# A change to a kernel

A Trainium2 kernel in raw Bass. Each change is traced through the code before it is run; then its result is given, and at the end why.

## The inputs

From the reference program:

~~~python
D_MODEL = 1024
BATCH = 1
SEQ = 256
DEPTH = 1
DEC_BATCH = 8
DEC_SEQ = 1
PAST_LEN = 2048
PAGE_SIZE = 128
N_MEM = 256
SSM_HEADS = 16
SSM_HEAD_DIM = 64
SSM_INNER = SSM_HEADS * SSM_HEAD_DIM
SSM_STATE = 128
SSM_GROUPS = 4
SSM_CONV = 4
SSM_CONV_DIM = SSM_INNER + 2 * SSM_GROUPS * SSM_STATE
SSD_CHUNK = 128
SC_WIDTH = D_MODEL
SC_CONV = 3
IN_PROJ_DIM = SSM_INNER + SSM_CONV_DIM + SSM_HEADS + 3 * SC_WIDTH + 2 * D_MODEL
XA_HEADS = 4
XA_HEAD_DIM = D_MODEL // XA_HEADS
N_EXPERTS = 32
TOP_K = 4
D_FF = D_MODEL
SWIGLU_LIMIT = 7.0
SWIGLU_ALPHA = 1.702
MOE_BLOCK = 128
EPS = 1e-6
kernel_name = 'hybrid_ssd_shortconv_memxattn_moe_step'
~~~

The reference program's inputs, by name, type and shape:

~~~text
x_prompt: float32 [1, 256, 1024]
x_sample: float32 [8, 1, 1024]
mem_prompt: float32 [1, 256, 1024]
state_ssm: float32 [1, 8, 16, 64, 128]
state_mamba_conv: float32 [1, 8, 3, 2048]
state_short_conv: float32 [1, 8, 2, 1024]
cache_mem_k: float32 [1, 8, 256, 4, 256]
cache_mem_v: float32 [1, 8, 256, 4, 256]
norm_mix: float32 [1, 1024]
w_in: float32 [1, 1024, 8208]
w_mconv: float32 [1, 4, 2048]
b_mconv: float32 [1, 2048]
dt_bias: float32 [1, 16]
a_log: float32 [1, 16]
d_skip: float32 [1, 16]
norm_ssm: float32 [1, 1024]
w_sconv: float32 [1, 3, 1024]
w_out: float32 [1, 1024, 1024]
norm_xattn: float32 [1, 1024]
norm_mem: float32 [1, 1024]
w_xq: float32 [1, 1024, 1024]
w_xk: float32 [1, 1024, 1024]
w_xv: float32 [1, 1024, 1024]
w_xo: float32 [1, 1024, 1024]
norm_moe: float32 [1, 1024]
w_router: float32 [1, 1024, 32]
b_router: float32 [1, 32]
w_gate_up: float32 [1, 32, 1024, 2048]
b_gate_up: float32 [1, 32, 2048]
w_down: float32 [1, 32, 1024, 1024]
b_down: float32 [1, 32, 1024]
norm_final: float32 [1024]
~~~

## The kernel

This version passes the check below. Parts that the changes do not touch are left out, as marked.

~~~python
from contextlib import ExitStack
import concourse.bass as bass
from concourse import mybir
F32 = mybir.dt.float32
I32 = mybir.dt.int32
ALU = mybir.AluOpType
ACT = mybir.ActivationFunctionType
AX = mybir.AxisListType
P = 128
D = 1024
KB = D // P
TP, TS = 256, 8
T = TP + TS
TILES = [(0, 128), (128, 128), (256, 8)]
TILES_P = [(0, 128), (1, 128)]
H, HD, NST, G = 16, 64, 128, 4
CONV = 2048
XB = CONV // P
NM, XH = 256, 4
E, CAP, LIMIT, ALPHA = 32, 64, 7.0, 1.702
PAIRS, MAXP = E // 2, -(-T // CAP)
SLOTS, CW = 4, 512
EPS = 1e-6
A_, D_ = "act", "dve"
PLAN = [("xT", 8, A_), ("par0", 1, A_), ("rbc", 1, D_), ("xb", 4, A_), ("memT", 2, A_),
        ("xb", 1, A_), ("memT", 2, A_), ("xb", 1, A_), ("dt", 1, D_), ("par1", 1, A_), ("xb", 2, A_),
        ("mbc", 1, D_), ("xb", 1, A_), ("mst", 1, A_), ("xb", 1, A_), ("sst", 1, A_), ("xb", 1, A_), ("dtt", 1, D_),
        ("xb", 3, A_), ("acum", 1, D_), ("xb", 2, A_)]
PLAN += [("cc", 4, A_), ("cv", 2, D_), ("xs0", 1, D_), ("cv", 1, D_), ("xs0", 1, D_), ("cv", 1, D_),
         ("btok0", 1, A_), ("cc", 1, A_), ("xs1", 1, D_), ("cc", 1, A_), ("xs1", 1, D_), ("cc", 1, A_),
         ("btok1", 1, A_), ("cc", 1, A_), ("cv", 4, D_)]
def ssd_step(n):
    jobs = [("sc", 1, D_)] if n < 2 * G else []
    return jobs + ([("y", 1, D_)] if n >= 2 else [])
STEP_AT = {("cb", 2): 0, ("cb", 3): 1, ("cb", 5): 2, ("cb", 7): 3, ("z", 0): 4, ("z", 2): 5, ("z", 3): 6,
           ("z", 5): 7, ("z", 6): 8, ("z", 7): 9}
for _j in range(8):
    PLAN += [("cb", 1, D_)]
    if _j < 2:
        PLAN += [("sin", 1, A_)]
    PLAN += ssd_step(STEP_AT["cb", _j]) if ("cb", _j) in STEP_AT else []
for _j in range(8):
    PLAN += [("z", 1, A_)]
    PLAN += ssd_step(STEP_AT["z", _j]) if ("z", _j) in STEP_AT else []
PLAN += [("fin", 2, A_), ("dec", 1, D_), ("brow", 2, A_)]
for _j in range(4):
    PLAN += [("ga", 2, A_), ("kp", 1, A_)]
for _j in range(8):
    PLAN += [("gb", 1, A_)]
    if _j >= 4:
        PLAN += [("gn", 1, A_)]
PLAN += [("kT", 4, A_), ("vp", 2, A_), ("wo", 8, D_), ("q", 2, D_), ("h1ss", 1, A_), ("q", 3, D_), ("qr", 1, A_), ("att", 1, A_),
         ("qb", 2, D_), ("q", 1, D_), ("att", 1, A_), ("qb", 2, D_), ("q", 1, D_), ("qb", 2, D_), ("q", 1, D_),
         ("qb", 2, D_), ("pT", 2, A_), ("qr", 1, A_), ("att", 2, A_), ("qb", 2, D_), ("o", 1, A_), ("qb", 2, D_), ("vp", 1, A_),
         ("qb", 2, D_), ("o", 1, A_), ("qb", 2, D_), ("vp", 1, A_), ("sT", 1, D_), ("pT", 2, A_), ("o", 2, A_),
# ... lines 56 to 63 stand in the diff
        JOB[_n, _seen.get(_n, 0)] = len(WHO)
        NAMES.append((_n, _seen.get(_n, 0)))
        _seen[_n] = _seen.get(_n, 0) + 1
        BANK.append(_banks[0][_i % len(_banks[0])] if _banks else len(WHO) % 8)
        PREV.append(_last.get(BANK[-1]))
        _last[BANK[-1]] = len(WHO)
# ... lines 70 to 86 left out
def build(nc, a, outs):
    with ExitStack() as ctx:
        def sb(name, shape, dt=F32):
            return ctx.enter_context(nc.sbuf_tensor(name, shape, dt))
        def sem(name):
            return ctx.enter_context(nc.semaphore(name))
        bank = [ctx.enter_context(nc.psum_tensor(f"bank{i}", [P, 512], F32)) for i in range(8)]
        ring = sb("ring", [P, SLOTS, 8, CW])
        wide = sb("wide", [P, 64 * T + KB * NM])
        projT = wide[:, 0:64 * T].rearrange("p (a b) -> p a b", b=T)
# ... lines 97 to 101 left out
        gmoe = sb("gmoe", [P, 4, 2])
        id4 = sb("id4", [P, E])
# ... lines 104 to 107 left out
        ident, ones, uinc, ustr = (sb(n, [P, P]) for n in ("ident", "ones", "uinc", "ustr"))
# ... lines 109 to 117 left out
        small = sb("small", [P, 320])
        rinv = sb("rinv", [P, T])
# ... lines 120 to 125 left out
        kept_x = kept[:, 0:176].rearrange("p (b n) -> p b n", b=XB)
        kept_cv = kept[:, 176:256].rearrange("p (b n) -> p b n", b=KB)
        R0, Z, GA, SCC, SCV, SCB, GB = 0, 16, 24, 32, 40, 48, 56
# ... lines 129 to 137 left out
        mstate = projT[0:24, GB:GB + 8, 0:256]
        sstate = projT[0:16, GA:GA + 4, 0:256]
        r0 = region(R0, 16)
# ... lines 141 to 147 left out
        gbr = region(GB, 8)
# ... lines 149 to 152 left out
        yT = projT[:, SCB:SCB + 8, :]
        u = projT[:, SCV:SCV + 8, :]
# ... lines 155 to 162 left out
        gbs = projT[:, GB:GB + 8, :]
# ... lines 164 to 167 left out
        qT = projT[:, Z:Z + 8, :]
        oT = projT[:, GA:GA + 8, :]
        pr = region(SCC, 8)[:, 0:2048].rearrange("p (t h m) -> p t h m", t=2, h=4)
        pT = region(SCV, 8)[:, 0:2048].rearrange("p (h m t) -> p h m t", h=4, m=2)
        sqh = projT[:, GB:GB + 8, :]
        junk = gbr[:, 0:256]
        scs = gbr[:, 256:320]
        sPT = gbr[:, 320:384].rearrange("p (m c) -> p m c", m=2)
# ... lines 176 to 182 stand in the diff
            at[0] += n
            return moe[:, at[0] - n:at[0]]
        xtok = cut(3 * D).rearrange("p (t n) -> p t n", t=3)
        acc = cut(3 * D).rearrange("p (t n) -> p t n", t=3)
        selT = cut(3 * P).rearrange("p (t n) -> p t n", t=3)
        selG = cut(3 * P).rearrange("p (t n) -> p t n", t=3)
        xg = cut(KB * P).rearrange("p (k n) -> p k n", k=KB)
        gT = cut(T)
        onehot = cut(2 * P).rearrange("p (u n) -> p u n", u=2)
        mrows, srows = [xtok[64:75, 2, :], xtok[96:107, 2, :]], moe[0:10, at[0] + 4096:at[0] + 5120]
        first_acts = moe[:, at[0]:at[0] + 4096]
        gate, up, sig = (cut(D).rearrange("p (h n) -> p h n", h=2) for _ in range(3))
        actT = cut(KB * P).rearrange("p (k n) -> p k n", k=KB)
        ytok = cut(D)
        rkp = cut(3 * (MAXP + 1) * E).rearrange("p (t n) -> p t n", t=3)
        gts = cut(3 * E).rearrange("p (t n) -> p t n", t=3)
        lg = cut(3 * E).rearrange("p (t n) -> p t n", t=3)
        msk = cut(3 * E).rearrange("p (t n) -> p t n", t=3)
        eqm = cut(3 * E).rearrange("p (t n) -> p t n", t=3)
        cum = cut(3 * E).rearrange("p (t n) -> p t n", t=3)
        zer = cut(E)
# ... lines 204 to 209 stand in the diff
        MW, MB_, SW, NSSM, NMIX, NXA, NMEM, NMOE, NFIN = 0, 64, 80, 104, 112, 120, 128, 136, 144
        bank_filled, act_emptied, dve_emptied = sem("bank_filled"), sem("act_emptied"), sem("dve_emptied")
        act_step, dve_step, pool_step = sem("act_step"), sem("dve_step"), sem("pool_step")
        slot_full = [sem(f"slot_full{i}") for i in range(6)]
        moe_full = [sem(f"moe_full{i}") for i in range(9)]
# ... lines 215 to 222 left out
        names = ("consts_set", "ones_set", "x_summed", "x_root", "x_rms", "x_normed", "mem_summed", "mem_root", "mem_rms",
                 "mem_normed", "dsk_in", "dt_abs", "dt_exp", "dt_one", "dt_log", "a_exp", "dt_ready", "convolved", "conv_silu",
                 "cv_ready", "u_ready", "acum_read", "decay_out", "decay_used", "dw_exp", "xdte_ready", "seg_ready", "dcy_ready", "m_ready",
                 "ce_ready", "dec_ready", "state_new", "state_read", "z_silu", "gated", "u_squared",
                 "a_ready", "merged_ready", "h_squared", "h1_summed", "xn_ready",
                 "att_max", "probs_ready", "s_exp", "s_probs",
# ... lines 229 to 235 stand in the diff
        def filled(eng, name, k=0):
            i = JOB[name, k]
            eng.wait_ge(bank_filled, i + 1)
            return bank[BANK[i]]
        def emptied(eng, name, k=0):
            i = JOB[name, k]
            eng.wait_ge(act_emptied if WHO[i] == A_ else dve_emptied, emptied_before(i + 1, WHO[i]))
        def free_bank(pe, name, k=0):
            i = JOB[name, k]
            if PREV[i] is not None:
                w = WHO[PREV[i]]
                pe.wait_ge(act_emptied if w == A_ else dve_emptied, emptied_before(PREV[i] + 1, w))
            return bank[BANK[i]]
# ... lines 249 to 254 left out
        mslot += [x.rearrange("p (k n) -> p k n", k=8) for x in (
            first_acts, tokT[:].rearrange("p s a b -> p (s a b)")[:, 0:4096], wide[:, GB * T:GB * T + 4096])]
# ... lines 257 to 282 left out
        for name, _, i, _ in WEIGHTS:
# ... lines 284 to 318 left out
        def _(sp):
# ... lines 320 to 322 left out
            def early(i):
# ... lines 324 to 340 left out
                if i == 4:
                    sp.dma_start(gmoe[:], a["norm_moe"][0].rearrange("(s p m) -> p s m", p=P, m=2)).then_inc(S["bias_in"], 16)
                    for q in range(4):
                        sp.dma_start(bgu[32 * q:32 * q + 32, :], a["b_gate_up"][0][:, q * CW:q * CW + CW])\
                            .then_inc(S["bias_in"], 16)
                    sp.dma_start(brt[:], a["b_router"][0].partition_broadcast(P)).then_inc(S["bias_in"], 16)
                    sp.dma_start(wrt[:], a["w_router"][0].rearrange("(k p) n -> p k n", p=P)).then_inc(S["bias_in"], 16)
                    sp.dma_start(gfin[:], a["norm_final"].partition_broadcast(P)).then_inc(S["gfin_in"], 16)
            for i, (name, src, where, free) in enumerate(WEIGHTS):
# ... lines 350 to 370 left out
            def first_chunk(j):
                i = FIRST_SLOT[j]
                sp.dma_start(chunk_view(i, j), moe_chunk(0, j)).then_inc(moe_full[i], 16)
            filled(sp, "so", 0)
            for q in range(4):
                sp.dma_start(bgu_crossed[32 * q:32 * q + 32, :], a["b_gate_up"][0][:, (q ^ 1) * CW:(q ^ 1) * CW + CW])\
# ... lines 377 to 387 stand in the diff
                i, j = RING[(g - AHEAD) % 8], g % 12
                sp.dma_start(chunk_view(i, j), moe_chunk(pair, j)).then_inc(moe_full[i], 16)
            for g, done_stages in zip(range(AHEAD, AHEAD + 8), (1, 2, 3, 5, 6, 7, 8, 9)):
                sp.wait_ge(S["stage_done"], done_stages)
# ... lines 392 to 394 left out
            with sp.Fori(0, n * (PAIRS // 2) + (PAIRS // 2 - 1)) as it:
                for g in range(17, 41):
                    sp.wait_ge(S["stage_done"], it * 24 + (g - 7))
                    refill(g, (it * 2 + g // 12) % PAIRS)
            for g in range(12 * PAIRS - 7, 12 * PAIRS):
                sp.wait_ge(S["stage_done"], n * (12 * PAIRS) + (g - 7))
# ... lines 401 to 406 left out
            sp.dma_start(outs[0][0, 0:P, :], acc[:, 0, :]).then_inc(S["y_out"], 16)
            for h in range(2):
                sp.wait_ge(S["y_ready"], 2 + h)
                sp.dma_start(outs[0][0, P:2 * P, 512 * h:512 * h + 512], acc[:, 1, 512 * h:512 * h + 512])\
                    .then_inc(S["y_out"], 16)
            sp.wait_ge(S["y_ready"], 4)
            sp.dma_start(outs[1].rearrange("b s n -> (b s) n"), acc[0:TS, 2, :]).then_inc(S["y_out"], 16)
            sp.wait_ge(S["y_out"], 64)
        @block.gpsimd
        def _(pool):
            st = Steps(pool, pool_step)
            pool.memset(ones[:], 1.0).then_inc(S["ones_set"], 1)
            for m in (ident, uinc, ustr):
# ... lines 420 to 422 left out
            for m, op in ((uinc, ALU.is_ge), (ustr, ALU.is_gt)):
                st(pool.affine_select(out=m[:], in_=m[:], compare_op=op, fill=0.0, base=0,
                                      pattern=[[1, P]], channel_multiplier=-1))
            pool.iota(iota[:], pattern=[[1, CAP]], base=1, channel_multiplier=0,
# ... lines 427 to 463 left out
            pool.dma_start(outs[6][0, 0].rearrange("(m p) h d -> p m (h d)", p=P), vtok).then_inc(S["v_out"], 16)
            pool.wait_ge(S["k_out"], 16)
            pool.wait_ge(S["v_out"], 16)
# ... lines 467 to 469 left out
            for i in range(2):
                cols = slice(1024 * i, 1024 * i + 1024)
                pool.dma_start(outs[3][0, 0][:, cols], mrows[i][0:3, :]).then_inc(S["mrows_out"], 16)
                pool.dma_start(outs[8][0, :, 2, cols], mrows[i][3:11, :]).then_inc(S["mrows_out"], 16)
# ... lines 474 to 480 left out
        def _(s):
            st, done = Steps(s, act_step), InOrder(act_emptied, A_)
            def copy(out, in_, scale=1.0):
                return s.activation(out, in_, ACT.Copy, scale=scale)
# ... lines 485 to 496 left out
            def root(acc, col, n, sem_):
# ... lines 498 to 517 left out
            s.activation(alog[:], alog[:], ACT.Exp).then_inc(S["a_exp"], 1)
            s.wait_ge(S["dt_abs"], 1)
            s.activation(dw[:, 1], dw[:, 1], ACT.Exp, scale=-1.0).then_inc(S["dt_exp"], 1)
# ... lines 521 to 534 left out
            copy(kept_x, projT[:, R0:R0 + XB, T - 11:T]).then_inc(S["raw_kept"], 1)
# ... lines 536 to 542 left out
            s.activation(small[:, 64:112], small[:, 64:112], ACT.Exp).then_inc(S["dw_exp"], 1)
# ... lines 544 to 584 left out
            s.activation(dec, dec, ACT.Exp).then_inc(S["dec_ready"], 1)
# ... lines 586 to 588 left out
            s.activation(projT[:, Z:Z + 8, :], projT[:, Z:Z + 8, :], ACT.Silu).then_inc(S["z_silu"], 1)
# ... lines 590 to 616 left out
            for k in range(KB):
                emptied(s, "wo", k)
                copy(xnT[:, k, :], hT[:, k, :], pcol(NXA + k)).then_inc(S["xn_ready"], 1)
# ... lines 620 to 654 left out
            s.activation(sP, sP, ACT.Exp, bias=small[0:32, 32:33], accum_out=small[0:32, 33:34]).then_inc(S["s_exp"], 1)
# ... lines 656 to 658 left out
            def copy_so(i):
                move("so", i, stok[:, i // 2, i % 2 * 512:i % 2 * 512 + 512], 512)
            def copy_sx(i):
                b = filled(s, "sx", i)
                for j in range(2):
                    h = 2 * (i % 2) + j
                    ins = copy(oT[:, 2 * h:2 * h + 2, TP + i // 2 * 4:TP + i // 2 * 4 + 4],
# ... lines 666 to 669 left out
                done(ins, "sx", i)
# ... lines 671 to 678 left out
            s.activation(small[:, 300:301], eps[:], ACT.Sqrt)
            def raw_tokens(h):
                for t, n in TILES_P:
                    move("xtok", 3 * h + t, acc[0:n, t, 512 * h:512 * h + 512], 512, n)
                if h == 0:
# ... lines 684 to 689 stand in the diff
                if k < KB - 1:
                    copy(xnT[:, k, :], hT[:, k, :], pcol(NMOE + k)).then_inc(S["hg_ready"], 1)
                if k == 4:
                    raw_tokens(0)
            b = filled(s, "rs")
            s.wait_ge(S["rr_one"], 1)
            s.activation(rr[:, 0:2], b[:, 0:2], ACT.Sqrt, bias=eps[:, 0:1], scale=1.0 / D).then_inc(S["rr_root"], 1)
# ... lines 697 to 714 stand in the diff
                    copy(xgt[:, 512 * h:512 * h + 512], bank[4 + h][:, :]).then_inc(S["xgt_ready"], 1)
            def experts(at, first=False, final=False):
                def sigmoid(e):
                    s.wait_ge(S["g_ready"], at(2, e + 1))
                    s.activation(sig[:, e, :], gate[:, e, :], ACT.Sigmoid, scale=ALPHA).then_inc(S["sig_ready"], 1)
                def copy_turned(e):
                    s.wait_ge(S["turned"], at(2, e + 1))
                    copy(actT[:, 4 * e:4 * e + 4, :], bank[2 * e][:, :].rearrange("p (k n) -> p k n", k=4))\
                        .then_inc(S["actT_ready"], 1)
                def copy_y(e):
                    s.wait_ge(S["stage_done"], at(12, 10 + 2 * e))
                    for q in range(1 if final and e else 2):
                        copy(ytok[64 * e:64 * e + 64, 512 * q:512 * q + 512], bank[6 + e][64 * q:64 * q + 64, :])\
# ... lines 728 to 734 left out
                if first:
# ... lines 736 to 738 left out
            experts(first_pair, first=True)
# ... lines 740 to 745 left out
            s.activation(small[:, 301:302], eps[:], ACT.Sqrt)
            for i, t in enumerate((0, 1, 2)):
                n = TILES[t][1]
                s.wait_ge(S["tile_done"], i + 1)
                st(s.activation(xtok[0:n, t, :], acc[0:n, t, :], ACT.Square, accum_out=rfin[0:n, t:t + 1]))
# ... lines 751 to 753 left out
        def _(v):
            st, done = Steps(v, dve_step), InOrder(dve_emptied, D_)
            def bc(x, n):
                return x.unsqueeze(2).to_broadcast([x.shape[0], x.shape[1], n])
# ... lines 758 to 882 left out
            v.wait_ge(S["raw_kept"], 1)
# ... lines 884 to 899 left out
            v.tensor_copy(kept_cv, cv[:, :, T - 10:T]).then_inc(S["cv_kept"], 1)
# ... lines 901 to 913 left out
            def ssd_step(n):
# ... lines 915 to 940 left out
                if n >= 2:
                    c, g = divmod(n - 2, G)
                    cols = slice(c * P, c * P + P)
# ... lines 944 to 965 left out
            for i in range(TS):
# ... lines 967 to 970 left out
                rows = [bcr[i % 2][:, j].unsqueeze(2).to_broadcast([P, G, 2, P]) for j in range(2)]
# ... lines 972 to 974 left out
                v.tensor_tensor(out=by_group(prod), in0=rows[1], in1=by_group(s_), op=ALU.mult).then_inc(S["state_read"], 1)
# ... lines 976 to 1022 left out
            def probabilities(hh):
                for t in range(2):
# ... lines 1025 to 1028 left out
                    v.tensor_tensor(out=p, in0=p, in1=bc(r, 256), op=ALU.mult).then_inc(S["probs_ready"], 1)
            def sample_scores(n):
# ... lines 1031 to 1041 left out
                done(ins, "qb", n)
# ... lines 1043 to 1064 left out
            for n in range(10, 16):
                sample_scores(n)
            b = filled(v, "sT")
            st(v.tensor_reduce(small[0:32, 32:33], b[0:32, 0:256], AX.X, ALU.max, negate=True))
            done(v.tensor_copy(sP, b[0:32, 0:256]), "sT")
# ... lines 1070 to 1081 stand in the diff
            for k in range(KB):
                add_to_h("xo", k)
# ... lines 1084 to 1089 stand in the diff
                        st(ins)
                    else:
                        ins.then_inc(S["sq_summed"], 1)
                if k == 5:
                    router_scratch()
            v.wait_ge(S["rr_root"], 1)
            emptied(v, "rs")
            v.reciprocal(rr[:, 0:3], rr[:, 0:3]).then_inc(S["rr_ready"], 1)
            v.wait_ge(S["rr_ready"], 1)
            for t, (_, n) in enumerate(TILES):
                b = filled(v, "rt", t)
                done(v.scalar_tensor_tensor(out=lg[0:n, t], in0=b[0:n, 0:E], scalar=rr[0:n, t:t + 1],
                                            in1=brt[0:n, :], op0=ALU.mult, op1=ALU.add), "rt", t)
            emptied(v, "rt", 2)
# ... lines 1104 to 1106 left out
            fourth = top[:, :, 3:4].to_broadcast([P, 3, E])
            v.tensor_tensor(out=eqm, in0=lg, in1=fourth, op=ALU.is_equal)
            st(v.tensor_tensor(out=msk, in0=lg, in1=fourth, op=ALU.is_gt))
            st(v.tensor_reduce(need[:, 0:3], msk, AX.X, ALU.add))
# ... lines 1111 to 1114 left out
            st(v.tensor_tensor(out=cum, in0=cum, in1=bc(need[:, 0:3], E), op=ALU.is_le))
            st(v.tensor_tensor(out=eqm, in0=eqm, in1=cum, op=ALU.mult))
            v.tensor_tensor(out=msk, in0=msk, in1=eqm, op=ALU.add).then_inc(S["mask_ready"], 1)
            v.wait_ge(S["mask_ready"], 1)
            def slots_of(x):
                return x.rearrange("p t (j c) -> p t j c", j=2)
            ranks = iota[:].unsqueeze(1).unsqueeze(1).to_broadcast([P, 3, 2, CAP])
            def ranked(dst, e0):
                return v.tensor_tensor(out=slots_of(dst), in0=ranks, op=ALU.is_equal,
                                       in1=rkp[:, :, bass.ds(e0, 2)].unsqueeze(3).to_broadcast([P, 3, 2, CAP]))
            def select(e0):
                ranked(selT, e0).then_inc(S["sel_ready"], 1)
            b = filled(v, "rank")
            for t, (_, n) in enumerate(TILES):
                ins = v.scalar_tensor_tensor(out=rkp[0:n, t, 0:E], in0=b[0:n, t * E:t * E + E], scalar=1.0,
                                             in1=msk[0:n, t], op0=ALU.add, op1=ALU.mult)
            ins = v.scalar_tensor_tensor(out=rkp[32:32 + TS, 2, 0:E], in0=b[0:TS, 2 * E:3 * E], scalar=1.0,
                                         in1=msk[0:TS, 2], op0=ALU.add, op1=ALU.mult)
            done(ins, "rank")
            emptied(v, "rank")
            v.wait_ge(S["consts_set"], 2)
# ... lines 1136 to 1154 stand in the diff
            st(v.tensor_scalar(small[0:1, 1:2], small[0:1, 0:1], float(CAP), None, ALU.is_gt))
            for p in range(2, MAXP):
                st(v.scalar_tensor_tensor(out=small[0:1, 1:2], in0=small[0:1, 0:1], scalar=float(CAP * p),
                                          in1=small[0:1, 1:2], op0=ALU.is_gt, op1=ALU.add))
            v.tensor_copy(npass[0:1, 0:1], small[0:1, 1:2]).then_inc(S["passes_ready"], 1)
# ... lines 1160 to 1173 stand in the diff
                if j == 0:
                    for h in range(2):
                        rows = slice(32 * h, 32 * h + TS)
                        ins = v.tensor_tensor(out=acc[0:TS, 2, 512 * h:512 * h + 512] if last else acc[rows, 2, 0:512],
                                              in0=bank[5 if last else 6][rows, :], in1=acc[rows, 2, 0:512], op=ALU.add)
                    return ins.then_inc(S["scat_read"], 1)
                t, h = order[j]
                dst = acc[:, t, 512 * h:512 * h + 512]
                return v.tensor_tensor(out=dst, in0=bank[j - 1 if last else 6 + j % 2][:, :], in1=dst, op=ALU.add)\
                    .then_inc(S["scat_read"], 1)
            def experts(at, pair, after, buf, first=False, final=False):
                if not final:
                    if not first:
                        v.wait_ge(S["xy_full"], at(2, 0))
                    select(at(2, 2))
                if not first:
                    v.wait_ge(S["gt_full"], at(1, 0))
                st(ranked(selG, at(2, 0)))
                v.tensor_tensor(out=slots_of(selG), in0=slots_of(selG), op=ALU.mult,
                                in1=gts[:, :, bass.ds(pair * 2, 2)].unsqueeze(3).to_broadcast([P, 3, 2, CAP]))\
                    .then_inc(S["selg_ready"], 1)
                if not final:
                    v.wait_ge(S["stage_done"], at(12, 1))
                    mark(after, 1 - buf)
                for e in range(2):
                    v.wait_ge(S["stage_done"], at(12, 4 + 4 * e))
                    v.tensor_scalar(gate[:, e, :], bank[2 * e][:, :], LIMIT, None, ALU.min).then_inc(S["g_ready"], 1)
                    st(v.tensor_scalar(up[:, e, :], bank[2 * e + 1][:, :], LIMIT, -LIMIT, ALU.min, ALU.max))
# ... lines 1202 to 1207 left out
                    if e == 0 and not first:
# ... lines 1209 to 1213 left out
                v.tensor_copy(gT, bank[4][:, 0:T]).then_inc(S["gT_ready"], 1)
# ... lines 1215 to 1223 left out
            v.wait_ge(S["stage_done"], last_pair(n)(12, 12))
            v.tensor_copy(ytok[64:128, 512:1024], bank[7][64:128, :]).then_inc(S["ytok_ready"], 1)
# ... lines 1226 to 1233 left out
            for i in range(3):
                for j in ((1, 2), (3, 4), (0,))[i]:
                    accumulate(beyond(n), j, True)
                v.wait_ge(S["scat_read"], beyond(n)(5, (-3, -1, 0)[i]))
                v.memset(small[:, 310 + i:311 + i], 0.0).then_inc(S["tile_done"], 1)
# ... lines 1239 to 1242 left out
        def _(pe):
            last = [None]
            def mm(out, lhsT, rhs, start=True, stop=True):
                last[0] = pe.matmul(out, lhsT, rhs, start=start, stop=stop)
                return last[0]
            in_order = InOrder(bank_filled)
            def close(name, k=0):
                in_order(last[0], name, k)
# ... lines 1251 to 1398 left out
            def ssd_step(n):
                if n < 2 * G:
                    c, g = divmod(n, G)
                    cols = slice(c * P, c * P + P)
# ... lines 1403 to 1573 left out
            b = free_bank(pe, "sP")
# ... lines 1575 to 1577 left out
            close("sP")
            emptied(pe, "sP")
            def weigh_caches(i):
                grp, hh = divmod(i, 2)
                vals = [cache_in(pe, f"V{2 * grp + j}") for j in range(2)]
                b = free_bank(pe, "so", i)
                for m in range(2):
                    for x in range(4):
                        mm(b[32 * x:32 * x + 32, :], sPT[:, m, :], vals[x // 2][:, x % 2, m, hh * 512:hh * 512 + 512],
                           m == 0, m == 1)
                close("so", i)
            def turn_values(i):
                emptied(pe, "so", i)
                b = free_bank(pe, "sx", i)
# ... lines 1592 to 1594 left out
                close("sx", i)
# ... lines 1596 to 1604 left out
            def route(k):
                if k < KB - 1:
                    pe.wait_ge(S["hg_ready"], k + 1)
                else:
                    pe.wait_ge(S["hg_last"], 1)
                for t, (c, n) in enumerate(TILES):
                    if k == 0:
                        free_bank(pe, "rt", t)
# ... lines 1613 to 1625 stand in the diff
                for t, (c, n) in enumerate(TILES):
                    j = 3 * (k // 4) + t
                    if k % 4 == 0:
                        free_bank(pe, "xtok", j)
                    b = bank[BANK[JOB["xtok", j]]]
                    turn(b[0:n, k % 4 * P:k % 4 * P + P], hT[:, k, c:c + n])
                    if k % 4 == 3:
                        close("xtok", j)
            def cache_rows(name, k, src, n):
                b = free_bank(pe, name, k)
                for i in range(4):
                    turn(b[0:n, i * P:i * P + P], src[:, 4 * k + i, :])
                close(name, k)
            def stay_warm(times):
                for _ in range(times):
                    pe.matmul(bank[4][:, 0:256], ident[:], bgu[:, 0:256], start=True, stop=True)
# ... lines 1642 to 1676 stand in the diff
                pe.wait_ge(S["sel_ready"], count)
                for h in range(2):
                    rows = slice(32 * h, 32 * h + TS)
                    mm(bank[4 + h][:, :], selT[rows, 2, :], xtok[rows, 2, 0:512], True, False)
                for h in range(2):
                    for t in range(2):
                        mm(bank[4 + h][:, :], selT[:, t, :], xtok[:, t, 512 * h:512 * h + 512], False, t == 1)
                    last[0].then_inc(S["xy_full"], 1)
            def turn_rows(count):
                for h in range(2):
                    pe.wait_ge(S["xgt_ready"], count + h)
                    for i in range(4):
                        src = xgt[:, 512 * h:512 * h + 512].rearrange("p (s d m) -> p s m d", d=P, m=2)
                        turn(bank[4 + h][:, i * P:i * P + P], src[:, i // 2, i % 2, :])
                    last[0].then_inc(S["xgt_turned"], 1)
            def scatter(at):
                pe.wait_ge(S["ytok_ready"], at(4, 0))
                pe.wait_ge(S["gT_ready"], at(1, 0))
                for h in range(2):
                    mm(bank[6][32 * h:32 * h + TS, :], gT[:, TP:T], ytok[:, 512 * h:512 * h + 512])
                last[0].then_inc(S["scat_full"], 1)
                for j in range(1, 5):
                    t, h = (j - 1) // 2, (j - 1) % 2
                    if j > 1:
                        pe.wait_ge(S["scat_read"], at(5, j - 6))
                    mm(bank[6 + j % 2][:, :], gT[:, t * P:t * P + P], ytok[:, 512 * h:512 * h + 512])
                    last[0].then_inc(S["scat_full"], 1)
            def last_scatter(at):
                pe.wait_ge(S["ytok_ready"], at(4, 0))
                pe.wait_ge(S["gT_ready"], at(1, 0))
                for t in range(2):
                    for h in range(2):
                        mm(bank[2 * t + h][:, :], gT[:, t * P:t * P + P], ytok[:, 512 * h:512 * h + 512])
                        last[0].then_inc(S["scat_full"], 1)
                for h in range(2):
                    mm(bank[5][32 * h:32 * h + TS, :], gT[:, TP:T], ytok[:, 512 * h:512 * h + 512])
                last[0].then_inc(S["scat_full"], 1)
            def hidden_bias(at, buf):
                pe.wait_ge(S["onehot_ready"], at(1, 1))
                for e in range(2):
                    for b in range(2):
                        for h in range(2):
                            rows = 32 * (2 * b + (h ^ e))
                            mm(bank[2 * e + b][64 * h:64 * h + 64, :], onehot[rows:rows + 32, buf, 64 * e:64 * e + 64],
                               (bgu, bgu_crossed)[e][rows:rows + 32, :], True, False)
            def output_bias(buf):
                for e in range(2):
                    rows = slice(64 + 32 * e, 96 + 32 * e)
# ... lines 1725 to 1745 stand in the diff
                    i = RING[(g - AHEAD) % 8] if g >= AHEAD else FIRST_SLOT[j]
                    fill = 16 * ((g - AHEAD) // 8 + 2)
                    if g < AHEAD:
                        pe.wait_ge(moe_full[i], 16)
                    elif final:
# ... lines 1751 to 1754 left out
                def gate_up(e, part):
                    w = landed(4 * e + part)
                    for m in range(2):
                        k = 2 * part + m
                        for b in range(2):
                            for h in range(2):
                                mm(bank[2 * e + b][64 * h:64 * h + 64, :], xg[:, k, 64 * e:64 * e + 64],
                                   w[:, m, (2 * b + h) * CW:(2 * b + h + 1) * CW], False, k == KB - 1)
                    last[0].then_inc(S["stage_done"], 1)
                def turn_acts(e):
                    pe.wait_ge(S["act_ready"], at(2, e + 1))
                    for i in range(4):
                        turn(bank[2 * e][:, i * P:i * P + P], neighbours(up[:, e, :], 4)[:, 0, i, :])
                    last[0].then_inc(S["turned"], 1)
                def down(e):
                    pe.wait_ge(S["actT_ready"], at(2, e + 1))
                    for part in range(2):
                        w = landed(8 + 2 * e + part)
                        for m in range(4):
                            if final and e == 1 and part == 1 and m == 2:
                                pe.wait_ge(last_half, 16)
                            for q in range(2):
                                mm(bank[6 + e][64 * q:64 * q + 64, :], actT[:, 4 * e + m, 64 * part:64 * part + 64],
                                   w[:, m, q * CW:q * CW + CW], False, part == 1 and m == 3)
# ... lines 1779 to 1791 stand in the diff
                turn_acts(0)
                if not first:
                    scatter(at)
                gate_up(1, 2)
                gate_up(1, 3)
                if not first:
                    pe.wait_ge(S["scat_read"], at(5, 0))
                if final:
                    output_bias(buf)
# ... lines 1801 to 1806 stand in the diff
                    output_bias(buf)
                    down(0)
                    pe.wait_ge(S["xg_ready"], at(2, 3))
                pe.wait_ge(S["selg_ready"], at(1, 1))
                for t, (c, r) in enumerate(TILES):
                    turn(bank[4][:, c:c + r], selG[0:r, t, :])
                last[0].then_inc(S["gt_full"], 1)
                down(1)
            experts(first_pair, 0, 0, first=True)
# ... lines 1816 to 1828 left out
def kernel(**inputs):
# ... lines 1830 to 1839 left out
    outs = [nc.dram_tensor(f"out_{i}", shape, _mybir.dt.float32, kind="ExternalOutput").ap()
            for i, shape in enumerate(_OUTS)]
# ... lines 1842 to 1844 left out
~~~

## The check

Each version is built for the chip and then run in the instruction-level simulator with its race detector on. The run must end, and the outputs must be finite and agree with the reference within bounds. A version can fail by a data race, a semaphore race, a deadlock, NaN or inf, wrong values, a read of memory that it has not written, or a refusal by the build. The simulator fills memory that was never written with NaN and refuses most reads of bytes that still belong to an earlier tile.

## Change 1, to the kernel above

~~~diff
--- before.py
+++ after.py
@@ -56,8 +56,8 @@
          ("sP", 1, A_), ("so", 2, A_), ("sx", 1, A_), ("so", 1, A_), ("sx", 1, A_), ("so", 1, A_), ("sx", 2, A_),
          ]
 PLAN += [("xo", 5, D_, (0, 1)), ("xtok", 3, A_, (3, 4, 5)), ("xo", 3, D_, (1, 0)),
-         ("rs", 1, A_, (1,)), ("rt", 3, D_, (2, 6, 7)), ("xtok", 3, A_, (3, 4, 5)), ("mrow", 4, A_, (0, 1, 6, 7)),
-         ("srow", 2, A_, (0, 3)), ("rank", 1, D_, (2,)), ("total", 1, D_, (5,))]
+         ("rs", 1, A_, (0,)), ("rt", 3, D_, (2, 6, 7)), ("xtok", 3, A_, (3, 4, 5)), ("rank", 1, D_, (6,)),
+         ("total", 1, D_, (7,)), ("mrow", 4, A_, (4, 5)), ("srow", 2, A_, (4, 5))]
 JOB, WHO, NAMES, BANK, PREV, _seen, _last = {}, [], [], [], [], {}, {}
 for _n, _k, _w, *_banks in PLAN:
     for _i in range(_k):
@@ -176,7 +176,7 @@
         sP = gbr[0:32, 384:640]
         qrows = gbr[:, 640:1664]
         stok = region(SCB, 8)[:, 0:2048].rearrange("p (g n) -> p g n", g=2)
-        sqo = projT[:, GB:GB + 8, :]
+        sqo = projT[:, R0:R0 + 8, :]
         moe = projT[:, 0:GB, :].rearrange("p a b -> p (a b)")
         at = [0]
         def cut(n):
@@ -204,6 +204,7 @@
         top = cut(24).rearrange("p (t n) -> p t n", t=3)
         need = cut(8)
         rr, rfin = cut(4), cut(4)
+        units = cut(9)
         assert at[0] <= GB * T
         def pcol(i):
             return par[:, i // P, i % P:i % P + 1]
@@ -229,7 +230,7 @@
                  "lg_ready", "lg_exp", "mask_ready", "rr_one", "passes_ready", "hg_ready", "hg_last", "sq_summed", "raw_kept", "cv_kept", "rr_ready",
                  "rr_root", "xtok_ready", "gfin_in", "bias_in", "crossed_in",
                  "mrows_out", "srows_out", "rows_kept", "k_out", "v_out", "fin_out", "y_out", "copy_out",
-                 "stage_done", "xy_full", "xgt_ready", "xgt_turned", "xg_ready", "scat_full", "scat_read", "turned",
+                 "stage_done", "xy_full", "xg_gathered", "xg_quarter", "xgt_ready", "xgt_turned", "xg_ready", "scat_full", "scat_read", "turned",
                  "gt_full", "g_ready", "sig_ready", "act_ready", "actT_ready", "ytok_ready", "gT_ready",
                  "gates_ready", "sel_ready", "selg_ready", "onehot_ready", "tile_done", "f_rms", "y_ready")
         S = {n: sem(n) for n in names}
@@ -377,11 +378,9 @@
                     .then_inc(S["crossed_in"], 16)
             for e in range(2):
                 sp.dma_start(acc[64 + 32 * e:96 + 32 * e, 2, :], a["b_down"][0]).then_inc(S["crossed_in"], 16)
-            for j, name, k in ((2, "so", 1), (4, "so", 1), (5, "so", 3), (0, "so", 3), (6, "so", 3), (1, "xo", 3), (3, "xo", 7)):
+            for j, name, k in ((2, "so", 1), (4, "so", 1), (5, "so", 3), (0, "so", 3), (6, "so", 3), (8, "so", 3), (1, "xo", 3), (3, "xo", 7)):
                 filled(sp, name, k)
                 first_chunk(FIRST_SLOT.index(j))
-            filled(sp, "rs")
-            first_chunk(8)
             filled(sp, "xtok", 5)
             first_chunk(7)
             def refill(g, pair):
@@ -684,6 +683,7 @@
                     move("xtok", 2, acc[0:TS, 2, 0:512], 512, TS)
                 else:
                     copy(acc[32:32 + TS, 2, 0:512], filled(s, "xtok", 5)[0:TS, 0:512])
+            s.wait_ge(S["v_out"], 16)
             for k in range(KB):
                 emptied(s, "xo", k)
                 s.activation(sqo[:, k, :], hT[:, k, :], ACT.Square).then_inc(S["h_squared"], 1)
@@ -697,18 +697,19 @@
             done(s.activation(rr[0:TS, 2:3], b[0:TS, 2:3], ACT.Sqrt, bias=eps[0:TS, 0:1], scale=1.0 / D), "rs")
             raw_tokens(1)
             emptied(s, "xtok", 4)
-            s.wait_ge(S["v_out"], 16)
             s.wait_ge(S["rr_ready"], 1)
             done(copy(xtok[32:32 + TS, 2, 0:512], filled(s, "xtok", 5)[0:TS, 0:512], rr[0:TS, 2:3]), "xtok", 5)
             copy(xtok[0:TS, 2, 0:512], acc[0:TS, 2, 0:512], rr[0:TS, 2:3]).then_inc(S["xtok_ready"], 1)
-            for t, n in TILES_P:
-                copy(xtok[0:n, t, :], acc[0:n, t, :], rr[0:n, t:t + 1]).then_inc(S["xtok_ready"], 1)
+            for h in range(2):
+                for t, n in TILES_P:
+                    cols = slice(512 * h, 512 * h + 512)
+                    copy(xtok[0:n, t, cols], acc[0:n, t, cols], rr[0:n, t:t + 1]).then_inc(S["xtok_ready"], 1)
+            s.wait_ge(S["lg_ready"], 1)
+            s.activation(gts, gts, ACT.Exp).then_inc(S["lg_exp"], 1)
             for k in range(4):
                 move("mrow", k, mrows[k // 2][:, k % 2 * 512:k % 2 * 512 + 512], 512, 11)
             for k in range(2):
                 move("srow", k, srows[:, 512 * k:512 * k + 512], 512, 10)
-            s.wait_ge(S["lg_ready"], 1)
-            s.activation(gts, gts, ACT.Exp).then_inc(S["lg_exp"], 1)
             def copy_rows(count):
                 for h in range(2):
                     s.wait_ge(S["xy_full"], count + h)
@@ -1070,12 +1071,17 @@
             v.wait_ge(S["s_exp"], 1)
             st(v.reciprocal(small[0:32, 33:34], small[0:32, 33:34]))
             v.tensor_scalar(sP, sP, small[0:32, 33:34], None, ALU.mult).then_inc(S["s_probs"], 1)
+            def mark(pair, buf):
+                v.tensor_copy(onehot[:, buf].rearrange("p (j c) -> p j c", j=2), bc(id4[:, bass.ds(pair * 2, 2)], CAP))\
+                    .then_inc(S["onehot_ready"], 1)
             def router_scratch():
                 v.wait_ge(S["v_out"], 16)
                 v.wait_ge(S["fin_out"], 16)
                 v.wait_ge(S["bias_in"], 112)
                 st(v.memset(eqm, 0.0))
                 st(v.memset(zer, 0.0))
+                st(v.memset(units, 0.0))
+                st(v.memset(units[:, 0:9:4], 1.0))
                 st(v.memset(rkp, 0.0))
                 st(v.memset(lg, 0.0))
                 v.memset(rr, 1.0).then_inc(S["rr_one"], 1)
@@ -1084,6 +1090,8 @@
                 if k == KB - 1:
                     emptied(v, "xo", k)
                     v.tensor_scalar(xnT[:, k, :], hT[:, k, :], pcol(NMOE + k), None, ALU.mult).then_inc(S["hg_last"], 1)
+                    filled(v, "xo", k)
+                    mark(0, 0)
                 elif k:
                     ins = add_square(k, sqo, 8)
                     if k < KB - 2:
@@ -1136,19 +1144,21 @@
             select(0)
             v.tensor_tensor(out=gts, in0=lg, in1=top[:, :, 0:1].to_broadcast([P, 3, E]), op=ALU.subtract)\
                 .then_inc(S["lg_ready"], 1)
-            b = filled(v, "total")
-            done(v.tensor_reduce(small[0:1, 0:1], b[0:1, 0:E], AX.X, ALU.max), "total")
-            def mark(pair, buf):
-                v.tensor_copy(onehot[:, buf].rearrange("p (j c) -> p j c", j=2), bc(id4[:, bass.ds(pair * 2, 2)], CAP))\
-                    .then_inc(S["onehot_ready"], 1)
-            mark(0, 0)
+            gains = gmoe[:].rearrange("p s m -> p (s m)")
             def spread_half(n, h):
                 v.wait_ge(S["xgt_turned"], n + (h + 1))
                 v.tensor_tensor(out=xg[:, 4 * h:4 * h + 4, :], in0=bank[4 + h][:, :].rearrange("p (k n) -> p k n", k=4),
-                                in1=bc(gmoe[:].rearrange("p s m -> p (s m)")[:, 4 * h:4 * h + 4], P), op=ALU.mult)\
-                    .then_inc(S["xg_ready"], 1)
-            v.wait_ge(S["bias_in"], 112)
-            spread_half(0, 0)
+                                in1=bc(gains[:, 4 * h:4 * h + 4], P), op=ALU.mult).then_inc(S["xg_ready"], 1)
+            for q in range(2):
+                v.wait_ge(S["xg_gathered"], q + 1)
+                v.tensor_tensor(out=xg[:, 2 * q:2 * q + 2, :],
+                                in0=bank[4 + q][:, 0:256].rearrange("p (k n) -> p k n", k=2),
+                                in1=bc(gains[:, 2 * q:2 * q + 2], P), op=ALU.mult).then_inc(S["xg_quarter"], 1)
+            v.wait_ge(S["xgt_turned"], 2)
+            v.tensor_tensor(out=xg[:, 4:8, :], in0=bank[6][:, :].rearrange("p (k n) -> p k n", k=4),
+                            in1=bc(gains[:, 4:8], P), op=ALU.mult).then_inc(S["xg_ready"], 2)
+            b = filled(v, "total")
+            done(v.tensor_reduce(small[0:1, 0:1], b[0:1, 0:E], AX.X, ALU.max), "total")
             for p in range(1, MAXP + 1):
                 st(v.tensor_scalar(rkp[:, :, p * E:p * E + E], rkp[:, :, 0:E], float(-CAP * p), None, ALU.add))
             emptied(v, "total")
@@ -1160,14 +1170,13 @@
             def spread(n):
                 for h in range(2):
                     spread_half(n, h)
-            spread_half(0, 1)
             v.wait_ge(S["lg_exp"], 1)
             st(v.tensor_tensor(out=gts, in0=gts, in1=msk, op=ALU.mult))
             st(v.tensor_reduce(need[:, 4:7], gts, AX.X, ALU.add))
             st(v.reciprocal(need[:, 4:7], need[:, 4:7]))
             v.tensor_tensor(out=gts, in0=gts, in1=bc(need[:, 4:7], E), op=ALU.mult).then_inc(S["gates_ready"], 1)
             v.wait_ge(S["gates_ready"], 1)
-            v.wait_ge(S["xtok_ready"], 3)
+            v.wait_ge(S["xtok_ready"], 5)
             n0, order = st.n, [None, (0, 0), (0, 1), (1, 0), (1, 1)]
             def accumulate(at, j, last=False):
                 v.wait_ge(S["scat_full"], at(5, (j - 1) % 5 - 4 if last else j - 4))
@@ -1613,13 +1622,17 @@
                     mm(bank[BANK[JOB["rt", t]]][0:n, 0:E], xnT[:, k, c:c + n], wrt[:, k, :], k == 0, k == KB - 1)
                     if k == KB - 1:
                         close("rt", t)
-            def sum_tokens():
+            def sum_early():
                 b = free_bank(pe, "rs")
                 pe.wait_ge(S["sq_summed"], 1)
+                for t, (c, n) in enumerate(TILES):
+                    mm(b[0:n, 0:3], rinv[:, c:c + n], units[:, 3 * t:3 * t + 3], t == 0, False)
+            def sum_last():
                 pe.wait_ge(S["h_squared"], 16)
-                for t, (c, n) in enumerate(TILES):
-                    mm(b[0:n, t:t + 1], rinv[:, c:c + n], ones[:, 0:1], True, False)
-                    mm(b[0:n, t:t + 1], sqo[:, KB - 1, c:c + n], ones[:, 0:1], False, True)
+                b = bank[BANK[JOB["rs", 0]]]
+                for t in (2, 0, 1):
+                    c, n = TILES[t]
+                    mm(b[0:n, 0:3], sqo[:, KB - 1, c:c + n], units[:, 3 * t:3 * t + 3], False, t == 1)
                 close("rs")
             def turn_tokens(k):
                 emptied(pe, "xo", k)
@@ -1642,35 +1655,16 @@
             pe.wait_ge(S["bias_in"], 112)
             for j in range(KB):
                 project("xo", (j,), "xo", oT)
+                if j == KB - 1:
+                    sum_early()
                 if j:
                     route(j - 1)
-                    turn_tokens(j - 1)
-            sum_tokens()
+                    if j < KB - 1:
+                        turn_tokens(j - 1)
+            sum_last()
             route(KB - 1)
+            turn_tokens(KB - 2)
             turn_tokens(KB - 1)
-            pe.wait_ge(S["raw_kept"], 1)
-            cache_rows("mrow", 0, kept_x, 11)
-            cache_rows("mrow", 1, kept_x, 11)
-            cache_rows("mrow", 2, kept_x, 11)
-            cache_rows("mrow", 3, kept_x, 11)
-            pe.wait_ge(S["cv_kept"], 1)
-            cache_rows("srow", 0, kept_cv, 10)
-            cache_rows("srow", 1, kept_cv, 10)
-            emptied(pe, "xtok", 5)
-            stay_warm(2)
-            pe.wait_ge(S["mask_ready"], 1)
-            b = free_bank(pe, "rank")
-            for t, (_, n) in enumerate(TILES):
-                for u in range(t):
-                    mm(b[0:n, t * E:t * E + E], ones[:, 0:n], msk[:, u], u == 0, False)
-                mm(b[0:n, t * E:t * E + E], ustr[0:n, 0:n], msk[0:n, t], t == 0, True)
-            close("rank")
-            b = free_bank(pe, "total")
-            for t, (_, n) in enumerate(TILES):
-                mm(b[:, 0:E], ones[0:n, :], msk[0:n, t], t == 0, t == 2)
-            close("total")
-            emptied(pe, "rank")
-            pe.wait_ge(S["xtok_ready"], 3)
             def neighbours(x, m):
                 return x.rearrange("t (s d m) -> t s m d", d=P, m=m)
             def gather(count):
@@ -1725,21 +1719,37 @@
                     for q in range(2):
                         mm(bank[6 + e][64 * q:64 * q + 64, :], onehot[rows, buf, 64 * e:64 * e + 64],
                            acc[rows, 2, q * CW:q * CW + CW], True, False)
-            def gather_turned(h):
-                for i in range(4):
+            def gather_turned(h, b, blocks):
+                for n, i in enumerate(blocks):
+                    out = b[:, n * P:n * P + P]
                     for t in (0, 1):
                         rows = xtok[:, t, 512 * h:512 * h + 512].rearrange("p (s d m) -> p s m d", d=P, m=2)
-                        mm(bank[4 + h][:, i * P:i * P + P], rows[:, i // 2, i % 2, :], selT[:, t, :], t == 0, False)
+                        mm(out, rows[:, i // 2, i % 2, :], selT[:, t, :], t == 0, False)
                     rows = slice(32 * h, 32 * h + TS)
                     ends = xtok[rows, 2, 0:512].rearrange("p (s d m) -> p s m d", d=P, m=2)
-                    mm(bank[4 + h][:, i * P:i * P + P], ends[:, i // 2, i % 2, :], selT[rows, 2, :], False, True)
-                last[0].then_inc(S["xgt_turned"], 1)
-            pe.wait_ge(S["sel_ready"], 1)
-            gather_turned(0)
-            emptied(pe, "srow", 1)
+                    mm(out, ends[:, i // 2, i % 2, :], selT[rows, 2, :], False, True)
+            for name, k in (("xo", 6), ("rs", 0), ("rt", 0), ("xtok", 3)):
+                emptied(pe, name, k)
             pe.wait_ge(S["crossed_in"], 96)
             hidden_bias(first_pair, 0)
-            emptied(pe, "total")
+            emptied(pe, "xtok", 4)
+            stay_warm(4)
+            pe.wait_ge(S["mask_ready"], 1)
+            b = free_bank(pe, "rank")
+            for t, (_, n) in enumerate(TILES):
+                for u in range(t):
+                    mm(b[0:n, t * E:t * E + E], ones[:, 0:n], msk[:, u], u == 0, False)
+                mm(b[0:n, t * E:t * E + E], ustr[0:n, 0:n], msk[0:n, t], t == 0, True)
+            close("rank")
+            b = free_bank(pe, "total")
+            for t, (_, n) in enumerate(TILES):
+                mm(b[:, 0:E], ones[0:n, :], msk[0:n, t], t == 0, t == 2)
+            close("total")
+            stay_warm(1)
+            pe.wait_ge(S["sel_ready"], 1)
+            pe.wait_ge(S["xtok_ready"], 3)
+            gather_turned(0, bank[4], (0, 1))
+            last[0].then_inc(S["xg_gathered"], 1)
             def experts(at, pair, buf, it=None, first=False, final=False):
                 def landed(j):
                     g = 12 * pair + j
@@ -1779,13 +1789,33 @@
                         last[0].then_inc(S["stage_done"], 1)
                 if not first:
                     hidden_bias(at, buf)
-                pe.wait_ge(S["xg_ready"], at(2, 1))
-                gate_up(0, 0)
                 if first:
-                    gather_turned(1)
-                gate_up(0, 1)
+                    emptied(pe, "xtok", 5)
+                    gather_turned(0, bank[5], (2, 3))
+                    last[0].then_inc(S["xg_gathered"], 1)
+                    pe.wait_ge(S["xg_quarter"], 1)
+                    gate_up(0, 0)
+                    emptied(pe, "rank")
+                    pe.wait_ge(S["xtok_ready"], 5)
+                    gather_turned(1, bank[6], range(4))
+                    last[0].then_inc(S["xgt_turned"], 2)
+                    pe.wait_ge(S["xg_quarter"], 2)
+                    gate_up(0, 1)
+                    pe.wait_ge(S["raw_kept"], 1)
+                    cache_rows("mrow", 0, kept_x, 11)
+                    cache_rows("mrow", 1, kept_x, 11)
+                else:
+                    pe.wait_ge(S["xg_ready"], at(2, 1))
+                    gate_up(0, 0)
+                    gate_up(0, 1)
                 pe.wait_ge(S["xg_ready"], at(2, 2))
                 gate_up(0, 2)
+                if first:
+                    cache_rows("mrow", 2, kept_x, 11)
+                    cache_rows("mrow", 3, kept_x, 11)
+                    pe.wait_ge(S["cv_kept"], 1)
+                    cache_rows("srow", 0, kept_cv, 10)
+                    cache_rows("srow", 1, kept_cv, 10)
                 gate_up(0, 3)
                 gate_up(1, 0)
                 gate_up(1, 1)
@@ -1801,6 +1831,8 @@
                     down(0)
                     turn_acts(1)
                 else:
+                    if first:
+                        emptied(pe, "srow", 1)
                     gather(at(1, 2))
                     turn_acts(1)
                     turn_rows(at(2, 1))
~~~

### Trace

1. Hunks in order.
- PLAN: "rs" moves to bank 0; "rank" to bank 6, "total" to bank 7, both now ahead of "mrow"/"srow", which use banks 4 and 5.
- `sqo` moves from blocks GB..GB+8 to R0..R0+8 of `projT`.
- New `units = cut(9)`; new semaphores `xg_gathered`, `xg_quarter`.
- SP: the chunk for slot 8 is issued after `filled(sp,"so",3)`, no longer after `filled(sp,"rs")`.
- ACT: `v_out` wait moves ahead of the squares; `xtok` copies split into halves (`xtok_ready` reaches 5); Exp of `gts` moves ahead of the mrow/srow moves.
- DVE: `mark(0,0)` moves into the xo loop at k=7; `units` memsets; first spread from banks 4, 5, 6; "total" read later; `xtok_ready` wait 5; a `bias_in` wait dropped.
- PE: `sum_early`/`sum_last`; `turn_tokens(6)` later; `hidden_bias`, rank, total, gathers and `cache_rows` rearranged.

2. Where `sqo` lands. Blocks 0..7 of `projT` are `moe` columns 0..2111 (8·264). `xtok` is the first cut, columns 0..3071; tile 0 is 0..1023, tile 1 is 1024..2047, tile 2 is 2048..3071. So `sqo` now aliases `xtok`. Block 7 is 1848..2111: `xtok` tile 1 columns 824..1023 and tile 2 columns 0..63. The moved `s.wait_ge(S["v_out"], 16)` guards against the outgoing DMA of `vtok`; whether other earlier users of the region are covered lies in lines left out.

3. Do the `xtok` writes overtake readers of `sqo`? ACT writes `xtok` after `s.wait_ge(S["rr_ready"], 1)`. `rr_ready` follows `emptied(v,"rs")`, which follows ACT's Sqrt after `filled(s,"rs")`, which PE raises at `close("rs")` on the last matmul of `sum_last`, the reader of `sqo[:, 7]`. DVE's `add_square` reads of blocks 0..6 end in `sq_summed`, which PE waits on in `sum_early`, before its matmuls. Both readers are chained ahead. `mrows` (tile 2, partitions 64..106) is written later still.

4. Slot 8. The old `filled(sp,"rs")` fits `mslot[8] = wide[:, GB*T:GB*T+4096]`, which held the old `sqo`. `FIRST_SLOT.index(8)` against the old `first_chunk(8)`: `FIRST_SLOT` is left out. The other tenants of that region are `sqh`, `junk`, `scs`, `sPT`, `sP`, `qrows`. The last printed reader is `weigh_caches(3)` reading `sPT`, whose final matmul raises "so" 3. DVE's write of `sP` precedes `s_probs` and the "sP" transposes that feed `sPT`. The DMA therefore comes after those uses.

5. `units`. Written at k=5 in `router_scratch`: zero, then 1.0 at columns 0, 4, 8, so `units[:, 3t:3t+3]` is the unit row for column t. Is the write ordered before PE's read in `sum_early`? PE waits `sq_summed`, raised by the `add_square` at k=6 (`k < KB - 2` false). The memsets are wrapped in `st`, the same chain that carries `rinv` between the `add_square` steps; `Steps` itself is left out. On the printed use, the k=6 instruction follows them through that chain. Nine more columns leave the `assert` little to object to: the cuts total about 13,800 of 14,784.

6. The "rs" accumulation, bank 0. The Trainium skill, "PSUM — Partial Sum Buffer", states that a first matmul clears the written bits over the bank on its quadrants and that later matmuls add where a bit is set. t=0 starts on 128 partitions, columns 0..2, setting all bits: column 0 gets tile 0's sums, columns 1, 2 get zero. t=1 adds into column 1, t=2 into column 2 on partitions 0..7, adding zero elsewhere. Between `sum_early` and `sum_last` PE runs `route(6)` only, on banks 2, 6, 7, so nothing clears bank 0. `sum_last` adds block 7 the same way; 0 times a finite square leaves the other columns intact.

7. Bank 0 availability and deadlock. xo banks run 0,1,0,1,0 then 1,0,1: xo6 is bank 0, xo7 bank 1. `free_bank(pe,"rs")` waits for xo6 emptied, which DVE does at k=6. `sq_summed` needs ACT's square of block 5 or 6, and ACT passes `raw_tokens(0)` at k=4, needing xtok 0..2 closed by `turn_tokens(3)` at j=4. All lie before j=7 on PE. Close order is xo7, rs, rt0..2 (`route(7)`), xtok3..5 (`turn_tokens(7)`), rank, total, mrow0..3, srow0..1, matching PLAN. DVE empties rank then total; ACT empties rs, xtok3..5, mrow, srow, also in order.

8. `mark(0,0)`. `onehot` starts at 3072+3072+384+384+1024+264 = 8200, blocks 31.06 to 32.03: the tail of `oT` (GA=24..31) and the head of `pr`. The last readers of `oT` are xo7's matmuls, and `filled(v,"xo",7)` stands directly before the write. `id4` is a constant whose setup is left out. `onehot_ready` still counts 1 here.

9. `hidden_bias(first_pair, 0)` writes banks 0..3. Last tenants: bank 0 rs, bank 1 xo7, bank 2 rt0, bank 3 xtok3. The list waits on ("xo",6), not ("xo",7). Is bank 1 left open? `emptied(pe,"rt",0)` counts DVE jobs cumulatively, and rt0 follows xo7 in DVE's order; `turn_tokens(7)` also begins with `emptied(pe,"xo",7)`. Bank 1 is free. Rank and total now use banks 6 and 7, and mrow/srow use 4 and 5, so no start flag touches the open groups in banks 0..3.

10. Banks 4..7, first pair.
- `stay_warm` writes bank 4 after `emptied(pe,"xtok",4)`.
- Gather blocks 0, 1 into bank 4 after `sel_ready` 1 and `xtok_ready` 3: increments are tile 2 (1), h=0 tiles (2, 3), which is all h=0 needs. Block 1's start clears bits only; block 0's finished data stays.
- Bank 5 after `emptied xtok 5`; DVE reads bank 4 meanwhile, a different bank.
- Bank 6 after `emptied(pe,"rank")` and `xtok_ready` 5.
- mrow0 (bank 4) and mrow1 (bank 5) follow `xg_quarter` 2, so both DVE reads are complete.
- Index map: blocks 2, 3 land at positions 0, 1 of bank 5 and feed `xg[:, 2:4]` with `gains[:, 2:4]`; correct.

11. Counts. `xgt_turned` +2 and `xg_ready` +2 keep the per-pair totals; `at(2,2)` = 2 is met by one increment. `xg_gathered` 1, 2 and `xg_quarter` 1, 2 come from in-order single producers. `output_bias` overwrites bank 6 after `xg_ready` 2 and bank 7 after the "total" read: the dropped `emptied(pe,"total")` is replaced by `turn_acts(0)`'s `act_ready` wait, raised by DVE after `emptied(v,"total")`. `gather` reuses banks 4, 5 after `emptied(pe,"srow",1)`. The dropped `bias_in` wait is covered by `router_scratch`.

12. ACT order. Exp waits `lg_ready`, raised after `select(0)`, which depends on no mrow work. The mrow moves precede the first sigmoid, and PE closes srow1 before `gate_up(0,3)`, so no cycle forms. `srows` sits in `ytok` (offset 4096), written later only after srow is emptied and the output DMA handling in left-out lines.

13. Weighing. No printed line gives a certain fault. The riskiest new accesses are the early slot-8 DMA, closed by `filled(sp,"so",3)`, the `sqo`/`xtok` alias, closed by `s.wait_ge(S["rr_ready"], 1)`, and PE's read of `units`, closed by the `sq_summed` wait. The forecast is a pass, with a data race as the residual risk.

Verdict before the run: it passes the check (chance of passing: 66 in 100).

### Result

The version passed the check. It also gave the right result on a Trainium2 chip.

## Why change 1 passed

A near version failed with a data race:

~~~text
PsumBankConflict: PSUM bank conflict (core 0): DVE READ(bank4) and the earlier PE WRITE(bank4) both use PSUM bank 4, partitions 0-31, and nothing orders them: the earlier instruction is PE instruction #1244 and engine DVE is only synchronized with PE instructions through #1238.
Prior Instruction I-4263 :  PE Matmult out=[dt.float32@bank4_set+384:[[512, 128], [1, 128]]] in=[dt.float32@wide_set+6400:[[18944, 8], [1, 128]], dt.float32@wide_set+2305:[[18944, 8], [2, 128]]] start_tensor_calc=False stop_tensor_calc=True tile_size=(32, 128) tile_position=(0, 0)  update:S[xg_gathered]++1
[cut]
~~~

From that version to this one (the hunks that bear on the fault; one other is left out):

~~~diff
--- before.py
+++ after.py
@@ -58,5 +58,5 @@
 PLAN += [("xo", 5, D_, (0, 1)), ("xtok", 3, A_, (3, 4, 5)), ("xo", 3, D_, (1, 0)),
          ("rs", 1, A_, (0,)), ("rt", 3, D_, (2, 6, 7)), ("xtok", 3, A_, (3, 4, 5)), ("rank", 1, D_, (6,)),
-         ("total", 1, D_, (7,)), ("mrow", 4, A_, (6, 7)), ("srow", 2, A_, (6, 7))]
+         ("total", 1, D_, (7,)), ("mrow", 4, A_, (4, 5)), ("srow", 2, A_, (4, 5))]
 JOB, WHO, NAMES, BANK, PREV, _seen, _last = {}, [], [], [], [], {}, {}
 for _n, _k, _w, *_banks in PLAN:
@@ -1153,8 +1153,8 @@
                 v.wait_ge(S["xg_gathered"], q + 1)
                 v.tensor_tensor(out=xg[:, 2 * q:2 * q + 2, :],
-                                in0=bank[4][:, 256 * q:256 * q + 256].rearrange("p (k n) -> p k n", k=2),
+                                in0=bank[4 + q][:, 0:256].rearrange("p (k n) -> p k n", k=2),
                                 in1=bc(gains[:, 2 * q:2 * q + 2], P), op=ALU.mult).then_inc(S["xg_quarter"], 1)
             v.wait_ge(S["xgt_turned"], 2)
-            v.tensor_tensor(out=xg[:, 4:8, :], in0=bank[5][:, :].rearrange("p (k n) -> p k n", k=4),
+            v.tensor_tensor(out=xg[:, 4:8, :], in0=bank[6][:, :].rearrange("p (k n) -> p k n", k=4),
                             in1=bc(gains[:, 4:8], P), op=ALU.mult).then_inc(S["xg_ready"], 2)
             b = filled(v, "total")
@@ -1720,12 +1720,13 @@
                         mm(bank[6 + e][64 * q:64 * q + 64, :], onehot[rows, buf, 64 * e:64 * e + 64],
                            acc[rows, 2, q * CW:q * CW + CW], True, False)
-            def gather_turned(h, blocks):
-                for i in blocks:
+            def gather_turned(h, b, blocks):
+                for n, i in enumerate(blocks):
+                    out = b[:, n * P:n * P + P]
                     for t in (0, 1):
                         rows = xtok[:, t, 512 * h:512 * h + 512].rearrange("p (s d m) -> p s m d", d=P, m=2)
-                        mm(bank[4 + h][:, i * P:i * P + P], rows[:, i // 2, i % 2, :], selT[:, t, :], t == 0, False)
+                        mm(out, rows[:, i // 2, i % 2, :], selT[:, t, :], t == 0, False)
                     rows = slice(32 * h, 32 * h + TS)
                     ends = xtok[rows, 2, 0:512].rearrange("p (s d m) -> p s m d", d=P, m=2)
-                    mm(bank[4 + h][:, i * P:i * P + P], ends[:, i // 2, i % 2, :], selT[rows, 2, :], False, True)
+                    mm(out, ends[:, i // 2, i % 2, :], selT[rows, 2, :], False, True)
             for name, k in (("xo", 6), ("rs", 0), ("rt", 0), ("xtok", 3)):
                 emptied(pe, name, k)
@@ -1790,11 +1791,12 @@
                     hidden_bias(at, buf)
                 if first:
-                    gather_turned(0, (2, 3))
+                    emptied(pe, "xtok", 5)
+                    gather_turned(0, bank[5], (2, 3))
                     last[0].then_inc(S["xg_gathered"], 1)
                     pe.wait_ge(S["xg_quarter"], 1)
                     gate_up(0, 0)
-                    emptied(pe, "xtok", 5)
+                    emptied(pe, "rank")
                     pe.wait_ge(S["xtok_ready"], 5)
-                    gather_turned(1, range(4))
+                    gather_turned(1, bank[6], range(4))
                     last[0].then_inc(S["xgt_turned"], 2)
                     pe.wait_ge(S["xg_quarter"], 2)
@@ -1830,9 +1832,9 @@
                     turn_acts(1)
                 else:
+                    if first:
+                        emptied(pe, "srow", 1)
                     gather(at(1, 2))
                     turn_acts(1)
                     turn_rows(at(2, 1))
-                    if first:
-                        emptied(pe, "srow", 1)
                     output_bias(buf)
                     down(0)
~~~

The easiest place to break is the first pair's split gather, where PE goes on to the second quarter with no wait on `xg_quarter` while DVE reads the first. It holds because the quarters use different banks: `gather_turned(0, bank[5], (2, 3))` on PE and `in0=bank[4 + q][:, 0:256]` on DVE.

In the near version both quarters were in bank 4. DVE read columns 0..255 after `xg_gathered` 1, and PE wrote blocks 2 and 3 into columns 256..511. The message shows I-4263 writing `bank4_set+384`, which is block 3 (3·128), and raising `xg_gathered`: the last matmul of that second gather. The DVE read is q=0: the message has DVE synchronized only through PE instruction #1238, six before #1244, and the second gather is six matmuls (two blocks of three), so DVE had passed only the wait for 1, which does not cover it.

The deciding rule comes from the Trainium skill, "PSUM — Partial Sum Buffer", and the message agrees: two engines on one bank and quadrant collide even on disjoint columns, with error 1004 and wrong reads. The near version on a chip: not run.

The move comes with guards. `emptied(pe, "xtok", 5)` now precedes the write to bank 5, and `emptied(pe, "rank")` the write to bank 6. The mrow jobs on banks 4 and 5 come after `pe.wait_ge(S["xg_quarter"], 2)`, and `emptied(pe, "srow", 1)` precedes `gather`, which reuses them.

The trace in hindsight. Step 10 decided it: "DVE reads bank 4 meanwhile, a different bank."

Step 5 is false in "the cuts total about 13,800 of 14,784": with `MAXP` = 5 and `units` included they total 14,713, so the `assert` holds with only 71 columns to spare. Step 4's list of the other tenants is incomplete: it omits `gbs` and `mstate`, and the 4096 columns from `GB * T` run 1984 columns past block 63 into the `KB * NM` tail of `wide`, whose users are left out. The figures of steps 8 and 12 stand: `onehot` spans 8200..8455, blocks 31.06 to 32.03, and `gate`, `up`, `sig` (3072) and `actT` (1024) put `ytok` at offset 4096.

Steps 2, 4, 5, 8 and 12 rested on left-out lines, among them `FIRST_SLOT`, `Steps`, `add_square` and the setup of `id4`. The simulator pass and the chip result settle those doubts for these runs.

To carry over. When a PSUM result is split so that DVE reads one part while PE writes the next, check that the parts lie in different banks or that a wait orders them; disjoint columns of one bank and quadrant still collide. Then check each newly used bank's last reader and next writer.
